# A change to a kernel

A Trainium2 kernel in raw Bass. Each change is traced through the code before it is run; then its result is given, and at the end why.

## The inputs

From the reference program:

~~~python
D_MODEL = 2048
BATCH = 1
SEQ = 256
DEPTH = 1
DEC_BATCH = 8
DEC_SEQ = 4
PAST_LEN = 2048
PAGE_SIZE = 128
D_MIX = D_MODEL
D_ATTN = D_MIX // 2
D_SSM = D_MIX - D_ATTN
HEAD_DIM = 64
N_HEADS = D_ATTN // HEAD_DIM
N_KV_HEADS = N_HEADS // 4
REP = N_HEADS // N_KV_HEADS
D_KV = N_KV_HEADS * HEAD_DIM
ROT_DIM = HEAD_DIM // 4
ROPE_THETA = 500000.0
WINDOW = 128
Q_BLOCK = 128
SSM_CH = 16
N_SSM_GROUPS = D_SSM // SSM_CH
SSM_STATE = 64
PROJ_COLS = D_ATTN + 2 * D_KV + D_SSM
N_EXPERT_GROUPS = 4
EXPERTS_PER_GROUP = 8
N_EXPERTS = N_EXPERT_GROUPS * EXPERTS_PER_GROUP
D_EXPERT = D_MODEL // 4
TOP_K_IN_GROUP = 2
DEEPNORM_ALPHA = (2.0 * DEPTH) ** 0.25
DEEPNORM_BETA = (8.0 * DEPTH) ** -0.25
LN_EPS = 1e-5
kernel_name = 'hymba_s5_swa_sink_hiermoe_deepnorm_adaln_step'
~~~

The reference program's inputs, by name, type and shape:

~~~text
x_prompt: float32 [1, 256, 2048]
x_sample: float32 [8, 4, 2048]
cache_k_win: float32 [1, 8, 128, 4, 64]
cache_v_win: float32 [1, 8, 128, 4, 64]
state_ssm_re: float32 [1, 8, 64, 64]
state_ssm_im: float32 [1, 8, 64, 64]
c_prompt: float32 [1, 2048]
c_sample: float32 [8, 2048]
ada_w: float32 [1, 2048, 12288]
ada_b: float32 [1, 12288]
w_in: float32 [1, 2048, 2560]
attn_sinks: float32 [1, 16]
ssm_lambda_re: float32 [1, 64, 64]
ssm_lambda_im: float32 [1, 64, 64]
ssm_log_step: float32 [1, 64]
ssm_b_re: float32 [1, 64, 64, 16]
ssm_b_im: float32 [1, 64, 64, 16]
ssm_c_re: float32 [1, 64, 16, 64]
ssm_c_im: float32 [1, 64, 16, 64]
ssm_d: float32 [1, 1024]
ssm_glu_w: float32 [1, 1024, 1024]
ssm_glu_b: float32 [1, 1024]
attn_norm_g: float32 [1, 1024]
ssm_norm_g: float32 [1, 1024]
w_out: float32 [1, 2048, 2048]
ln1_g: float32 [1, 2048]
ln1_b: float32 [1, 2048]
router_group_w: float32 [1, 2048, 4]
router_group_b: float32 [1, 4]
router_expert_w: float32 [1, 2048, 32]
router_expert_b: float32 [1, 32]
exp_w_gate: float32 [1, 32, 2048, 512]
exp_w_up: float32 [1, 32, 2048, 512]
exp_w_down: float32 [1, 32, 512, 2048]
ln2_g: float32 [1, 2048]
ln2_b: float32 [1, 2048]
~~~

## The kernel

This version passes the check below. Parts that the changes do not touch are left out, as marked.

~~~python
from contextlib import ExitStack
import numpy as np
import concourse.bass as bass
from concourse import mybir
F32 = mybir.dt.float32
I32 = mybir.dt.int32
ALU = mybir.AluOpType
ACT = mybir.ActivationFunctionType
AX = mybir.AxisListType
P = 128
D = 2048
KD = D // P
SEQ, NB, DS = 256, 8, 4
NS = NB * DS
T = SEQ + NS
# ... lines 16 to 20 left out
G, CH, ST = 64, 16, 64
NP = G // 2
E, EPG, NEG, FE = 32, 8, 4, 512
SLOTS = 64
XB = 2 * T // (SLOTS + 1)
NBLK = E + XB
FULL = 2 * T // SLOTS
EPS = 1e-5
ALPHA = 2.0 ** 0.25
BIG = 1e30
NO_ROW = 65536
Y_FILLED = 16 * NBLK * SLOTS // P
NROW = 9
# ... lines 34 to 39 stand in the diff
NPC = SEQ // QC
WARM = 5
LN_DONE = {"ln_in": 0, "ln2": 3}
TURN = [6.28125, float(np.float32(round((2 * np.pi - 6.28125) * 2 ** 20) / 2 ** 20))]
TURN.append(2 * np.pi - TURN[0] - TURN[1])
# ... lines 45 to 47 left out
R_P = R_J + NBLK
R_T = R_P + 1
R_W = R_T + T // SLOTS + 1
R_LTS = R_W + 1
# ... lines 52 to 58 stand in the diff
    c[:, C_ID:C_ID + P] = np.eye(P)
    c[:, C_ONE:C_ONE + P] = 1.0
    c[:, C_IOTA:C_IOTA + SLOTS] = np.arange(SLOTS)
    inv = (np.float32(500000.0) ** (-np.arange(8, dtype=np.float32) * np.float32(2.0) / np.float32(16))).astype(np.float32)
# ... lines 63 to 74 left out
    r[:, R_E:R_E + E] = np.arange(E)
# ... lines 76 to 79 left out
    r[:, R_J:R_J + NBLK] = np.arange(NBLK)
    r[:, R_P] = i
    r[:, R_W] = NO_ROW + 2 * (i % SLOTS) + i // SLOTS
    r[:, R_T:R_W] = [SLOTS * k + 1 for k in range(T // SLOTS + 1)]
# ... lines 84 to 93 left out
ADA_SSM = [[(2 + i // KD, i % KD) for i in range(4 * s, 4 * s + 4)] for s in range(8)]
# ... lines 95 to 98 left out
def chunk_plan():
    plan = [("adaq", 0, x) for x in range(8)]
    for j in range(1, 4):
        plan += [("adaq", j, x) for x in range(4)] + [("qkv", 3, j - 1)] + [("adaq", j, x) for x in range(4, 8)]
    plan += [("qkv", 3, 3)] + [("qkv", 4, j) for j in range(4)]
    plan += [("ada", v, k) for v, k in ADA_SSM[0]]
    for j in range(12):
        plan += [("qkv", QKV_ORDER[j // 4], j % 4)] + [("ada", v, k) for v, k in (ADA_SSM[j + 1] if j < 7 else [])]
    plan += [("glu", v, 0) for v in range(4)]
    plan += [("out", 0, 2), ("out", 0, 3)] + [("ada", v, k) for v, k in ADA_FIRST]
    for i in range(8):
        plan += ([("out", 1 + i // 2, 2 + i % 2)] if i < 6 else []) + [("ada", v, k) for v, k in ADA_UNIT[i]]
    plan += [("out", q, h) for q in range(4) for h in range(2)]
    return plan + [("ada", v, k) for v, k in ADA_LAST]
def pt_count(i):
    return sum(1 if u < NKV else 2 for u in range(i))
SHARED = {
# ... lines 116 to 145 left out
    "dr_ready": ("gx_ready", 5),
    "h2a_ready": ("sp_ready", 9),
    "y_all": ("rms_ready", 1),
    "lg_read": ("scale2_one", 1),
# ... lines 150 to 156 stand in the diff
def spread(ap, n):
    return ap.unsqueeze(len(ap.shape)).to_broadcast(list(ap.shape) + [n])
def spread_mid(ap, n):
    return ap.unsqueeze(1).to_broadcast([ap.shape[0], n, ap.shape[1]])
def build(nc, a, o, scratch):
    plan = chunk_plan()
    first = {}
    for n, c in enumerate(plan):
        first.setdefault(c, n)
    last_slot_uses = [len([n for n in range(len(plan)) if n % PRE_RING == s]) if s < PRE_RING else 0
                      for s in range(RING)]
    n_glu, n_out = first[("glu", 0, 0)], first[("out", 0, 2)]
    n_last = first[("ada",) + ADA_LAST[0]]
    slot_of = [PRE_RING + j if j < PRE_RING else (n_last + j) % PRE_RING for j in range(RING)]
    attn_dram, y_dram = scratch
# ... lines 172 to 189 stand in the diff
        sink = sb("sink", [P, NH])
        sinkc = sb("sinkc", [P, 1])
        mx, smx, nm, den, esink, rd = (sb(n, [P, 2, REP]) for n in ("mx", "smx", "nm", "den", "esink", "rd"))
        sden = sb("sden", [P, NB])
        smxx, ssmx, snm, sesink = (t[:, :, :].rearrange("p i r -> p (i r)") for t in (mx, smx, nm, esink))
        ssq, rms, srms = sb("ssq", [P, 3]), sb("rms", [P, 3]), sb("srms", [P, 3])
        ssq4 = sb("ssq4", [P, 2, NKV])
        cwt = sb("cwt", [P, 3, 2])
        rint = sb("rint", [1, I_N], I32)
# ... lines 199 to 209 stand in the diff
        tab = later[:, 8192:12288].rearrange("p (c q t) -> p c q t", c=2, q=NP)
        KC = BCf[:, 0:2048].rearrange("p (b d) -> p b d", b=NB)
        VC = BCf[:, 2048:4096].rearrange("p (b d) -> p b d", b=NB)
        kcT = later[:, 10240:12288].rearrange("p (b g w) -> p b g w", b=NB, g=2)
        UT = Hf[:, 3840:6144].rearrange("p (m r j) -> p m r j", m=8, r=QC)
        qkv = Xf[:, 0:3 * QKV].rearrange("p (b n) -> p b n", b=3)
        Pb = [Xf[:, 4608:5632].rearrange("p (h w) -> p h w", h=4), BCf[:, 2560:3584].rearrange("p (h w) -> p h w", h=4)]
        QS = Xf[:, 5632:6144].rearrange("p (b g r) -> p b g r", b=NB, g=2)
        crow = GEf[0:NROW, 0:2048]
        mod01 = Hf[:, 3840:4864].rearrange("p (v n) -> p v n", v=2)
        abT = Hf[:, 6048:6080].rearrange("p (k v q) -> p k v q", k=4, v=2)
        sum9 = Hf[:, 3072:3104]
        modT = Hf[:, 4864:5152].rearrange("p (v k r) -> p v k r", v=2, k=KD)
        QT = GEf[:, 0:8 * T].rearrange("p (i t) -> p i t", i=8)
        mask = GEf[:, 2304:2304 + M_N]
        PT = GEf[:, 2944:3968].rearrange("p (j h q) -> p j h q", j=2, h=4)
        KT = Hf[:, 3104:3680].rearrange("p (i t) -> p i t", i=2)
        BT = [BC[:, :, :, :], GEf[:, :].rearrange("p (r m n) -> p r m n", r=QC, m=8)]
        CA = later[:, 0:8192].rearrange("p (k c q n) -> p k c q n", k=QC, c=2, q=NP)
        CT = Xf[:, 0:2048].rearrange("p (c q n) -> p c q n", c=2, q=NP)
        sems = {}
        def S(name):
            name = SHARED[name][0] if name in SHARED else name
            if name not in sems:
                sems[name] = ctx.enter_context(nc.semaphore(name))
            return sems[name]
        landed = [S(f"landed{i}") for i in range(RING)]
        used = S("used")
# ... lines 238 to 246 left out
        ada = a["ada_w"][0].rearrange("(p k) n -> p k n", k=KD)
# ... lines 248 to 250 left out
        def load_chunks(sp, begin, end):
            for n in range(begin, min(end, len(plan))):
                kind, v, k = plan[n]
                slot = n % PRE_RING
                if n >= PRE_RING:
                    sp.wait_ge(used, n - PRE_RING + 1)
                dst = ring[:, slot, :]
                if kind == "ada":
                    src = ada[:, k, v * D:(v + 1) * D]
                elif kind == "adaq":
                    x, i = k // 4, k % 4
                    dst = dst.rearrange("p (k n) -> p k n", k=4)
                    src = ada[:, 4 * i:4 * i + 4, x * D + 512 * v:x * D + 512 * v + 512]
                elif kind == "qkv":
                    dst, src = dst.rearrange("p (k n) -> p k n", k=4), win[k][:, :, 512 * v:512 * v + 512]
                elif kind == "glu":
# ... lines 267 to 269 left out
                sp.dma_start(dst, src).then_inc(landed[slot], 16)
        def arrived(pe, n):
            pe.wait_ge(landed[n % PRE_RING], 16 * (n // PRE_RING + 1))
            return ring[:, n % PRE_RING, :]
        def ada_step(pe, v, k, b, k0=0, k1=KD - 1):
# ... lines 275 to 278 left out
            return mm.then_inc(used, 1)
# ... lines 280 to 297 left out
            nc.scalar.activation(st[0:n, b, 27:28], st[0:n, b, 26:27], ACT.Sqrt).then_inc(S("ln_std"), 1)
        def ln_sqrt(act, key):
            for b, n in BLK:
                ln_sqrt_of(act, key, b, n)
# ... lines 302 to 315 stand in the diff
        AB = [AB0, ABk[:, 0, :, :, :], ABk[:, 1, :, :, :], ABk[:, 2, :, :, :]]
        Cw = GEf[:, 2048:4096].rearrange("p (c m n) -> p c m n", c=2, m=8)
        tmpB = Hf[:, 0:2048].rearrange("p (i q n) -> p i q n", i=4, q=NP)
        Braw = Hf[:, 2048:3072].rearrange("p (c q n) -> p c q n", c=2, q=NP)
        pw = Hf[:, 5152:5408].rearrange("p (c k q) -> p c k q", c=2, k=QC)
        Gk = Hf[:, 5408:5664].rearrange("p (c k q) -> p c k q", c=2, k=QC)
        tq = Hf[:, 5664:6048].rearrange("p (i k q) -> p i k q", i=4, k=3)
        lam = later[0:NP, 10240:10496].rearrange("p (c n) -> p c n", c=2)
        lstep = later[0:NP, 10496:10498]
        dt2 = later[0:NP, 10498:10500]
        cw = later[0:NP, 8192:10240].rearrange("p (i n) -> p i n", i=16)
        srow = later[:, 10752:11264].rearrange("p (j c n) -> p j c n", j=2, c=2)
        vrow = later[0:32, 11264:11392]
        abrow = later[0:8, 11392:11904]
# ... lines 330 to 335 stand in the diff
        wide = MODf.rearrange("p (i n) -> p i n", i=2)
        q_part = Xf[0:NS, 4608:6144].rearrange("p (j n) -> p j n", j=3)
        Z = later[:, 6144:8448].rearrange("p (m t) -> p m t", m=8)
        gate = Hf[:, 3840:6144].rearrange("p (m t) -> p m t", m=8)
        zeros = Xf[:, 4096:4608]
        SR = later[:, 8448:8960].rearrange("p (c j n) -> p c j n", c=2, j=2)
        FR = later[0:64, 8960:9088]
        XA = [later[:, 0:2048], later[:, 2048:4096]]
        XAs = later[:, 4096:4608]
        GX, GXs = later[:, 6144:8192], later[:, 8192:8704]
        Ps = Hf[:, 0:1280].rearrange("p (b w) -> p b w", b=NB)
        PTc = Hf[:, 1280:2304].rearrange("p (b r) -> p b r", b=NB)
        PTn = Xf[0:NS, 4608:5632].rearrange("p (b r) -> p b r", b=NB)
        tmp = BCf[:, 0:1024].rearrange("p (i n) -> p i n", i=2)
        SP = BCf[:, 1024:1536]
        rs_row = Hf[0:1, 2704:2704 + SEQ + P]
        sq_out = BCf[:, 1536:1792]
        sum4 = BCf[:, 1792:1792 + NS]
        OS = BCf[:, 3584:4096].rearrange("p (b d) -> p b d", b=NB)
# ... lines 355 to 360 left out
        L = later
        g_q, b_q = L[:, 8704:9216], L[:, 9216:9728]
        dot, sq_junk, w_s = L[:, 9728:10752].rearrange("p (i n) -> p i n", i=2), L[:, 10752:11264], L[:, 11264:11776]
        R4 = BCf[:, 2048:2560]
        R4T = BCf[:, 1824:1888].rearrange("p (k r) -> p k r", k=KD)
        RW4 = BCf[0:4, 1888:1924]
        rw = BCf[:, 2560:2560 + 576].rearrange("p (k e) -> p k e", k=KD)
        rwg = BCf[:, 3136:3200].rearrange("p (k e) -> p k e", k=KD)
        rwe = BCf[:, 3200:3712].rearrange("p (k e) -> p k e", k=KD)
        rbias = BCf[:, 3712:3748]
        rc = BCf[:, 3748:3748 + R_LTS]
        Q4 = BCf[:, 3968:4096]
        LTS = MODf[:, 32:160]
        RT = Hf[:, 4608:4608 + 960].rearrange("p (i b e) -> p i b e", i=10, b=3)
        SC = Hf[:, 5568:5824].rearrange("p (b q r) -> p b q r", b=2, q=4)
        SCT = Hf[:, 5824:6080].rearrange("p (b t) -> p b t", b=2)
        zero72 = Hf[0:1, 5824:5896]
        SUM = Hf[:, 6080:6128].rearrange("p (b i q) -> p b i q", b=2, i=6)
        sm = Hf[:, 6128:6144]
        Ss, Shs = Xf[:, 4608:5120], Xf[:, 5120:5632]
        LG = Xf[:, 5632:5740].rearrange("p (b e) -> p b e", b=3)
        RK = Xf[:, 5740:5868].rearrange("p (b e) -> p b e", b=4)
# ... lines 383 to 388 stand in the diff
        E6 = stf[:, 0:12].rearrange("p (b i) -> p b i", b=2)
# ... lines 390 to 401 stand in the diff
        LAST_BANK = 7
        def mt_nth(i):
            return 6 if i == "samples" else i + 1 if i < 5 else i + 2
        def mt_count(i):
# ... lines 406 to 411 left out
        xT = BCf[:, 0:1024].rearrange("p (i k s) -> p i k s", i=2, k=4)
        SG = BCf[:, 1024:1536]
        AC = BCf[:, 1536:2048]
        aT = BCf[:, 2048:2304].rearrange("p (j s) -> p j s", j=4)
        sel = MODf[:, 1280:1472].rearrange("p (b s) -> p b s", b=3)
        YS = BCf[:, 2560:3584].rearrange("p (j n) -> p j n", j=2)
        hi = slice(64, 128)
        row_edge = MODf[:, 1024:1024 + 2 * E]
        edge_sign, edge_past = MODf[:, 1088:1088 + 2 * E], MODf[:, 1152:1152 + 2 * E]
        row_at, row_valid = MODf[:, 1216:1217], MODf[:, 1217:1218]
        def y_cols(q):
            at = q % 2 * 2 + q // 2
            return slice(512 * at, 512 * at + 512)
        def expert_loops(eng, body, start=0):
            with eng.Fori(start, start + FULL) as it:
                body(it)
            extra = eng.value_load(rint[0:1, I_EXTRA:I_EXTRA + 1], min_val=0, max_val=NBLK - FULL)
            with eng.Fori(start + FULL, start + NBLK) as it:
                with eng.If(extra > it - (start + FULL)):
                    body(it)
                    eng.nop()
                eng.nop()
            eng.nop()
            return extra
        g2_q, b2_q = X[:, 2, 512:1024], X[:, 2, 1024:1536]
        def moe_pool(pool):
            n = first[("out", 3, 1)]
            pool.wait_ge(landed[n % PRE_RING], 16 * (n // PRE_RING + 1))
            for r in range(0, NBLK * SLOTS, P):
# ... lines 441 to 454 stand in the diff
            sp.wait_ge(S("rint_ready"), since("rint_ready") + 4)
# ... lines 456 to 463 stand in the diff
        def moe_dve(dve, rows_done, go, count, xe, end_of, first_of, behind, both, product, lg, gm, m1, m2):
            V = nc.vector
            def select(it):
                for b, n in BLK:
# ... lines 468 to 475 left out
                V.tensor_scalar(slot_f[:, :, :], slot_f[:, :, :], float(SLOTS), None, ALU.subtract)\
                 .then_inc(S("sel_ready"), 1)
                dve.wait_ge(S("sel_ready"), it + 1)
# ... lines 479 to 484 left out
            def rows_of(e):
# ... lines 486 to 488 left out
                V.tensor_scalar(row_valid, row_valid, -float(NO_ROW), row_at, ALU.mult, ALU.add).then_inc(S("row_found"), 1)
# ... lines 490 to 492 left out
            def body(e):
# ... lines 494 to 500 left out
                dve.wait_ge(used, len(plan) + (e + 1) * RING)
# ... lines 502 to 505 left out
            dve.nop().then_inc(S("ys_dve"), 1)
# ... lines 507 to 509 left out
            some, wide, number = xk[:, :, 0], xk[:, :, 1], rc[:, R_E:R_E + E]
            key, key_at, to_first, first, end, named = (RT[:, i, j, :] for i, j in
                                                        ((3, 0), (3, 1), (3, 2), (8, 0), (8, 1), (8, 2)))
            own, spare = RT[0:E, 5, 0:2, :], RT[0:E, 5, 2, :]
            go(V.memset(xk[:, 0, 1:2], 0.0))
            go(V.tensor_tensor_scan(key_at, ones[:, 0:E], wide, 0.0, ALU.mult, ALU.add))
            go(V.scalar_tensor_tensor(out=key_at, in0=key_at, scalar=WIDE_STEP, in1=number, op0=ALU.mult, op1=ALU.subtract))
            go(V.scalar_tensor_tensor(out=key_at, in0=key_at, scalar=WIDE_FROM, in1=wide, op0=ALU.add, op1=ALU.mult))
            go(V.tensor_tensor(key, key_at, number, ALU.add), V.tensor_tensor(named, some, number, ALU.mult))
            go(V.scalar_tensor_tensor(out=spare, in0=ident[0:E, 0:E], scalar=1.0, in1=key[0:E, :],
                                      op0=ALU.mult, op1=ALU.mult, accum_out=xf[0:E, 3:4]))
            go(*[V.scalar_tensor_tensor(out=RT[0:E, 4, i, :], in0=key[0:E, :], scalar=xf[0:E, 3:4], in1=n[0:E, :],
                                        op0=ALU.is_lt, op1=ALU.mult, accum_out=xf[0:E, 4 + i:5 + i])
                 for i, n in enumerate((xe, some))])
            V.tensor_tensor(own, spread_mid(ident[0:E, 0:E], 2), spread(xf[0:E, 4:6], E), ALU.mult)\
             .then_inc(S("own_ready"), 1)
            dve.wait_ge(S("order_ps"), 1)
            go(V.tensor_copy(first, bank[:, 3, ORDER_AT:ORDER_AT + E]))
            go(V.tensor_tensor(to_first, first, first_of, ALU.subtract), V.tensor_tensor(end, first, xe, ALU.add),
               V.tensor_scalar(row_edge[:, 0:E], first, 2.0 * SLOTS, float(NO_ROW), ALU.mult, ALU.add))
            go(V.scalar_tensor_tensor(out=row_edge[:, E:], in0=count, scalar=2.0, in1=row_edge[:, 0:E],
                                      op0=ALU.mult, op1=ALU.add))
            rows_out(0)
            at, place = rc[0:NBLK, R_P:R_P + 1], bank[0:NBLK, 3, ORDER_AT + E:ORDER_AT + 2 * E]
            for i, (upto, op, part) in enumerate(((end[0:NBLK, :], ALU.is_le, some), (place, ALU.is_equal, named),
                                                  (place, ALU.is_lt, xe))):
                dve_chain.tick(V.scalar_tensor_tensor(out=RT[0:NBLK, 4, i, :], in0=upto, scalar=at, in1=part[0:NBLK, :],
                                                      op0=op, op1=ALU.mult, accum_out=xf[0:NBLK, i:i + 1]))
            go(V.tensor_scalar(behind[0:1, 0:1], end_of[0:1, E - 1:E], float(FULL), None, ALU.subtract),
               V.tensor_reduce(behind[0:1, 1:2].unsqueeze(2), some[0:1, :].unsqueeze(1), AX.X, ALU.add))
            V.nop().then_inc(S("xf_ready"), 1)
# ... lines 541 to 550 stand in the diff
            go(V.scalar_tensor_tensor(out=slot_f[:, :, :], in0=moved, scalar=float(SLOTS), in1=slot_f[:, :, :],
                                      op0=ALU.mult, op1=ALU.add))
            go(V.tensor_scalar(rsm[:, 6, 0, 0:2], slot_f[:, 2, :], 4.0, rc[:, R_Q:R_Q + 1], ALU.mult, ALU.add),
               V.tensor_scalar(rsm[:, 6, 1:3, 0:2], slot_f[:, 0:2, :], float(SLOTS), None, ALU.add),
               V.tensor_copy(row_at, rc[:, R_W:R_W + 1]),
               V.memset(edge_sign[:, 0:E], 1.0), V.memset(edge_sign[:, E:], -1.0))
            go(V.tensor_copy(slot_i[:, 0:2, :], rsm[:, 6, 1:3, 0:2]), V.tensor_copy(slot_i[:, 2, :], rsm[:, 6, 0, 0:2]))
            select(1)
            dve.wait_ge(used, len(plan))
            V.tensor_tensor(MOD[:, 3, :], bank[:, LAST_BANK, :], MOD[:, 3, :], ALU.add).then_inc(S("mod_ready"), 1)
            V.tensor_tensor(rsm[:, 1, :, :], lg, gm.to_broadcast([P, 3, NEG]), ALU.subtract).then_inc(S("lg_sub"), 1)
            V.tensor_tensor(m2, m2, m1, ALU.subtract).then_inc(S("lg_sub"), 1)
            dve.wait_ge(S("lg_exp"), 2)
            gv = rsm[:, 4, :, 0:1]
            go(V.tensor_reduce(gv, rsm[:, 1, :, :], AX.X, ALU.add))
            go(V.reciprocal(gv, gv), V.tensor_scalar(rsm[:, 5, :, 0:1], m2, 1.0, None, ALU.add))
# ... lines 567 to 575 stand in the diff
                                                      op0=ALU.subtract, op1=ALU.mult))
                dve_chain.settle(dve)
                V.scalar_tensor_tensor(out=x, in0=x, scalar=stf[:, 24 + b:25 + b], in1=GE[:, 1, :],
                                       op0=ALU.mult, op1=ALU.add).then_inc(S("x1_ready"), 1)
            dve.wait_ge(S("rint_ready"), since("rint_ready") + 4)
            expert_loops(dve, body)
            tail_dve(dve)
        def moe_act(act):
# ... lines 584 to 589 left out
            def body(e):
                rows_out(e + 1)
                act.wait_ge(used, len(plan) + e * RING + 8)
# ... lines 593 to 596 left out
                act.wait_ge(used, len(plan) + (e + 1) * RING)
                act.wait_ge(S("y_written"), Y_FILLED + 16 * e)
                nc.scalar.copy(YS[:, 0, :], bank[:, 4, :]).then_inc(S("ys_act"), 1)
            act.nop().then_inc(S("ys_act"), 1)
            rows_out(0)
            turned_out(0)
            act.wait_ge(S("lg_sub"), 1)
            nc.scalar.activation(rsm[:, 1, :, :], rsm[:, 1, :, :], ACT.Exp).then_inc(S("lg_exp"), 1)
            act.wait_ge(S("lg_sub"), 2)
# ... lines 606 to 611 stand in the diff
            tail_act(act)
        def moe_pe(pe):
            def gather_first(it):
                pe.wait_ge(S("sel_ready"), it + 1)
# ... lines 616 to 620 left out
                pe.matmul(bank[:, 3, ORDER_AT:ORDER_AT + 2 * E], ones[0:E, :],
                          RT[0:E, 5, 0:2, :].rearrange("p i e -> p (i e)"), start=True, stop=True)\
# ... lines 623 to 635 left out
            def turn(it):
                pe.wait_ge(S("rows_ready"), 2 * it + 2)
                for i in range(2):
                    for k in range(4):
                        mm = pe.transpose(bank[:, i, P * k:P * k + P], XG[:, i, k:512:4], ident)
                mm.then_inc(S("turn_ps"), 1)
            def body(e):
                place = pe.value_load(rint[0:1, bass.ds(e + I_PLACE, 1)], min_val=0, max_val=E - 1)
                pe.wait_ge(S("xg_ready"), 2 * e + 2)
                pe.wait_ge(S("sel_ready"), e + 2)
                for k in range(KD):
# ... lines 647 to 649 left out
                    elif k == 4:
                        gather_rows(1, 0)
                    elif k == 8:
                        gather_rows(1, 1)
                    elif k == 12:
                        gather_samples()
# ... lines 656 to 662 stand in the diff
                                       ring[:, at, 512 * (k % 4):512 * (k % 4) + 512], start=(k == 0), stop=(k == KD - 1))
                        if k % 4 == 3:
                            mm.then_inc(used, 1)
                turn(e + 1)
                pe.wait_ge(S("rint_ready"), since("rint_ready") + 4)
                pe.wait_ge(S("act_ready"), e + 1)
                for j in range(4):
                    mm = pe.transpose(bank[:, 3, SLOTS * j:SLOTS * j + SLOTS], AC[hi, j:FE:4], ident[hi, 64:128])
# ... lines 671 to 674 left out
                for j in range(4):
                    at = slot_of[8 + j]
                    pe.wait_ge(landed[at], 16 * (last_slot_uses[at] + 1) + 16 * place)
                    for c in range(4):
                        mm = pe.matmul(bank[64 * (c % 2):64 * (c % 2) + 64, 4 + c // 2, :], aT[:, j, :],
                                       ring[:, at, 512 * c:512 * c + 512], start=(j == 0), stop=(j == 3))
                    mm.then_inc(used, 1)
# ... lines 682 to 684 left out
            for i in range(3):
                mm = pe.matmul(bank[0:1, 3, NBLK * i:NBLK * i + NBLK], xf[0:NBLK, i:i + 1], ident[0:NBLK, 0:NBLK],
                               start=True, stop=True)
            mm.then_inc(S("xf_ps"), 1)
            pe.wait_ge(S("rint_ready"), since("rint_ready") + 4)
            expert_loops(pe, body)
            tail_pe(pe)
        Y = ring[:, 0:6, :].rearrange("p (b i) d -> p b i d", i=2)
# ... lines 693 to 698 left out
        def tail_pool(pool):
            pool.wait_ge(S("y_all"), since("y_all") + 1)
            for b in F_ORDER:
                for i in range(2):
                    rows = y_dram[:, :] if b < 2 else y_dram.rearrange("s (q n) -> (s q) n", q=4)
                    pool.indirect_dma_start(Y[:, b, i, :] if b < 2 else Yq[i], None, rows,
                                            bass.IndirectOffsetOnAxis(ap=slot_i[:, b, i:i + 1], axis=0))\
                        .then_inc(S(f"y_in{b}"), 16)
            pool.wait_ge(S("x1_ready"), 2)
            pool.dma_start(GE[:, 0, :], a["ln2_g"].to_broadcast([P, D])).then_inc(S("ln2_in"), 16)
            pool.dma_start(GE[:, 1, :], a["ln2_b"].to_broadcast([P, D])).then_inc(S("ln2_in"), 16)
# ... lines 710 to 713 left out
        def tail_sp(sp):
            sp.wait_ge(S("smp_out"), 1)
# ... lines 716 to 718 left out
            for b in range(2):
                for h in range(2):
                    c = slice(h * D // 2, (h + 1) * D // 2)
                    sp.wait_ge(S("x_out"), 2 * b + h + 1)
                    sp.dma_start(o["y_prompt"][0, P * b:P * b + P, c], X[:, b, c]).then_inc(S("out_done"), 16)
            for j in range(RING):
                sp.wait_ge(landed[j], 16 * (last_slot_uses[j] + E))
            sp.wait_ge(S("out_done"), 128)
        def tail_pe(pe):
# ... lines 728 to 737 left out
            pe.wait_ge(S("dw_ready"), 6)
# ... lines 739 to 770 left out
        def tail_dve(dve):
            V = nc.vector
            def go(i):
                dve_chain.tick(i)
                dve_chain.settle(dve)
            def add(n, y, at, gain, x, total):
                dve.wait_ge(S("y_ps"), n)
                go(V.tensor_tensor(y, bank[:, at, :], gain, ALU.mult))
# ... lines 779 to 784 left out
            def moments(b):
# ... lines 786 to 788 left out
                go(V.tensor_scalar(m[:, 0:2], m[:, 0:2], 1.0 / D, None, ALU.mult))
                go(V.tensor_tensor(m[:, 2:3], m[:, 0:1], m[:, 0:1], ALU.mult))
                V.scalar_tensor_tensor(out=m[:, 3:4], in0=m[:, 1:2], scalar=EPS, in1=m[:, 2:3],
                                       op0=ALU.add, op1=ALU.subtract).then_inc(S("ln_var"), 1)
            def norm(b):
                m = M2[:, b, :]
                dve.wait_ge(S("ln_std"), LN_DONE["ln2"] + 2 + b)
                go(V.reciprocal(m[:, 5:6], m[:, 4:5]))
                for h in range(2):
                    c = slice(h * D // 2, (h + 1) * D // 2)
                    x = X[:, b, c]
# ... lines 800 to 805 stand in the diff
            dve.wait_ge(S("smp_mom"), 1)
            go(V.tensor_scalar(mq[:, 24:26], bank[:, 7, 0:2], 1.0 / D, None, ALU.mult))
            V.tensor_tensor(mq[:, 23:24], mq[:, 24:25], mq[:, 24:25], ALU.mult).then_inc(S("mom_read"), 1)
            dve.wait_ge(S("mom_read"), 1)
            V.scalar_tensor_tensor(out=mq[:, 26:27], in0=mq[:, 25:26], scalar=EPS, in1=mq[:, 23:24],
                                   op0=ALU.add, op1=ALU.subtract).then_inc(S("ln_var"), 1)
# ... lines 812 to 816 left out
            go(V.scalar_tensor_tensor(out=xq, in0=xq, scalar=mq[:, 24:25], in1=g2_q, op0=ALU.subtract, op1=ALU.mult))
# ... lines 818 to 822 left out
        with nc.Block() as block:
            @block.sync
            def _(sp):
                load_chunks(sp, 0, n_glu + 5)
                sp.wait_ge(S("turned"), TURNS_Q0)
                for c, s in ((0, "re"), (1, "im")):
                    sp.dma_start(o["ssm_%s_prompt" % s].rearrange("o b (q h) n -> (o b q) (h n)", h=2), FR[32 * c:32 * c + 32, :])\
                      .then_inc(S("state_out"), 16)
                    sp.dma_start(o["ssm_%s_sample" % s][0].rearrange("(j b) (q h) n -> (b q) j (h n)", j=2, h=2), SR[:, c, :, :])\
                      .then_inc(S("state_out"), 16)
                load_chunks(sp, n_glu + 5, len(plan))
                sp.wait_ge(S("z_squared"), since("z_squared") + 16)
                sp.wait_ge(S("dots_done"), since("dots_done") + 8)
                sp.wait_ge(S("smp_x1"), since("smp_x1") + 1)
                for j in range(PRE_RING):
                    if j == PRE_RING - 1:
                        sp.wait_ge(S("smp_sq"), since("smp_sq") + 2)
                    load_expert_chunk(sp, 0, j)
                for j in range(PRE_RING, RING):
                    sp.wait_ge(used, n_last + j - PRE_RING + 1)
                    load_expert_chunk(sp, 0, j)
                moe_sp(sp)
            def u_out(copy, m):
                src = bank[:, m, 0:T]
                copy(UT[:, m, :, NSC:NC], src[:, 0:SEQ].rearrange("p (j r) -> p r j", r=QC)).then_inc(S("u_ready"), 1)
                copy(UT[:, m, :, 0:NSC], src[:, SEQ:T].rearrange("p (j r) -> p r j", r=QC)).then_inc(S("u_ready"), 1)
            @block.gpsimd
            def _(pool):
# ... lines 851 to 856 left out
                pool.dma_start(abrow, a["ada_b"][0, 0:2 * D].rearrange("(r n) -> r n", r=8)).then_inc(S("vec_in"), 16)
# ... lines 858 to 876 left out
                pool.wait_ge(used, first[("qkv", 4, 0)] + 1)
# ... lines 878 to 925 left out
                for g in range(2):
                    for r in range(REP):
                        nc.gpsimd.tensor_copy(QS[:, :, g, 4 * r:4 * r + 4],
                                              QT[:, 4 * g + r, SEQ:T].rearrange("p (b t) -> p b t", b=NB))\
                            .then_inc(S("qs_ready"), 1)
# ... lines 931 to 951 left out
                pool.dma_start(GEf[:, 0:D], a["ln1_g"].to_broadcast([P, D])).then_inc(S("ln1_in"), 16)
                pool.dma_start(GEf[:, D:2 * D], a["ln1_b"].to_broadcast([P, D])).then_inc(S("ln1_in"), 16)
# ... lines 954 to 957 left out
                pool.dma_start(rbias[:, NEG:], a["router_expert_b"].to_broadcast([P, E])).then_inc(S("rw_in"), 16)
# ... lines 959 to 967 left out
            def _(act):
# ... lines 969 to 990 left out
                def mod_in(j, v):
                    act.wait_ge(used, first[("adaq", j, 4 * v + 3)] + 1)
# ... lines 993 to 1018 left out
                for half in range(2):
                    act.wait_ge(used, first[("qkv", 3 + half, 3)] + 1)
# ... lines 1021 to 1027 left out
                def qkv_out(x):
                    c = QKV_ORDER[x]
                    act.wait_ge(used, first[("qkv", c, 3)] + 1)
# ... lines 1031 to 1070 left out
                def glu_gate(m):
                    if m % 2:
                        act.wait_ge(used, first[("glu", m // 2, 0)] + 1)
# ... lines 1074 to 1098 left out
                def parts_out(q):
                    if q < 7:
                        act.wait_ge(used, out_done(q))
# ... lines 1102 to 1164 left out
                def copied(n, dst, src):
# ... lines 1166 to 1226 left out
            def _(dve):
# ... lines 1228 to 1370 left out
                def go(*ins):
                    for i in ins:
                        dve_chain.tick(i)
                    dve_chain.settle(dve)
                def ca_part(i, k):
# ... lines 1376 to 1382 left out
                    V.tensor_tensor(di, di, w[1], ALU.subtract).then_inc(S("ca_ready"), 1)
# ... lines 1384 to 1415 left out
                for half in range(2):
                    dve.wait_ge(used, first[("qkv", 3 + half, 3)] + 1)
# ... lines 1418 to 1470 left out
                def rope(x):
                    lo, nh = ((DA, 4), (0, 8), (512, 8))[x]
                    dve.wait_ge(S("q_part_used"), x + 1)
                    for b, n in BLK:
# ... lines 1475 to 1482 left out
                        V.tensor_tensor(x1, w[0], w[1], ALU.subtract).then_inc(S("rope_ready"), 1)
# ... lines 1484 to 1496 left out
                def mod_out(v, b, k1=KD - 1):
                    dve.wait_ge(S("adab2_in"), 64)
                    dve.wait_ge(used, first[("ada", v, k1)] + 1)
# ... lines 1500 to 1540 left out
                V.tensor_tensor(sum4, sum4, ident[:, 96:128], ALU.add).then_inc(S("sum4_ready"), 1)
# ... lines 1542 to 1591 left out
                def blocks_out(q):
                    cols = slice(512 * q, 512 * q + 512)
                    dve.wait_ge(used, out_done(q))
# ... lines 1595 to 1689 left out
                for q in (4, 5, 6):
                    dve.wait_ge(used, out_done(q))
# ... lines 1692 to 1697 left out
                def moments(at, n, x):
# ... lines 1699 to 1701 left out
                    V.scalar_tensor_tensor(out=sm[:, at + 3:at + 4], in0=sm[:, at + 1:at + 2], scalar=EPS,
                                           in1=sm[:, at + 2:at + 3], op0=ALU.add, op1=ALU.subtract).then_inc(S("ms_ready"), 1)
# ... lines 1704 to 1709 left out
                dve.wait_ge(used, out_done(7))
# ... lines 1711 to 1727 left out
                stt(stf[:, 62:64], e_z2, EPS, v2(0), ALU.add, ALU.subtract).then_inc(S("ms_ready"), 1)
# ... lines 1729 to 1801 left out
                xe, end_of, first_of, behind = (xt[:, i, :] for i in range(4))
# ... lines 1803 to 1816 left out
            def _(pe):
# ... lines 1818 to 1823 left out
                def ada_quarter(j, v, i):
# ... lines 1825 to 1830 left out
                    mm.then_inc(used, 1)
# ... lines 1832 to 1841 left out
                def u_part(half, j):
# ... lines 1843 to 1848 left out
                    mm.then_inc(used, 1)
# ... lines 1850 to 1974 left out
                for s in range(12):
# ... lines 1976 to 1986 left out
                    mm.then_inc(used, 1)
# ... lines 1988 to 2013 left out
                def glu_part(m):
# ... lines 2015 to 2024 left out
                    mm.then_inc(used if m % 2 else S("glu_ps"), 1)
# ... lines 2026 to 2032 left out
                pe.wait_ge(S("qs_ready"), 8)
# ... lines 2034 to 2062 left out
                def project(q, half):
# ... lines 2064 to 2073 left out
                    mm.then_inc(used, 1)
# ... lines 2075 to 2261 left out
                for h in range(2):
# ... lines 2263 to 2265 left out
                    mm.then_inc(used, 1)
# ... lines 2267 to 2345 left out
~~~

## The check

Each version is built for the chip and then run in the instruction-level simulator with its race detector on. The run must end, and the outputs must be finite and agree with the reference within bounds. A version can fail by a data race, a semaphore race, a deadlock, NaN or inf, wrong values, a read of memory that it has not written, or a refusal by the build. The simulator fills memory that was never written with NaN and refuses most reads of bytes that still belong to an earlier tile.

## Change 1, to the kernel above

~~~diff
--- before.py
+++ after.py
@@ -34,6 +34,8 @@
 WIDE_FROM, WIDE_STEP = 4.5, 6.0
 PRE_RING = 6
 RING = 12
+STAGED = 4
+STAGE_AT = [14, 15, 12, 13]
 QC = 4
 NC = T // QC
 NSC = NS // QC
@@ -52,7 +54,8 @@
 R_N = R_LTS + P
 M_PREV, M_SELF, M_CACHE, M_NEW, M_N = 0, 128, 256, 384, 640
 I_EXTRA, I_PLACE, I_LIST, I_FIRST = 0, 1, 1 + NBLK, 1 + 2 * NBLK
-I_LIVE, I_N = I_FIRST + E, I_FIRST + E + 1
+I_LIVE, I_STEP = I_FIRST + E, I_FIRST + E + 1
+I_N = I_STEP + NBLK
 def constants():
     c = np.zeros((P, C_N), np.float32)
     i = np.arange(P)
@@ -150,7 +153,7 @@
     "xf_ready": ("q4_ready", 1),
     "rint_ready": ("msq_ready", 2),
     "slots_ready": ("sel_ready", 3),
-    "x_first": ("sel_ready", 4),
+    "copied": ("qs_ready", 8),
 }
 def since(name):
     return SHARED[name][1]
@@ -172,18 +175,18 @@
     with ExitStack() as ctx:
         def sb(name, shape, dt=F32):
             return ctx.enter_context(nc.sbuf_tensor(name, shape, dt))
-        ring = sb("ring", [P, RING, 2048])
+        slots = sb("slots", [P, RING * 2048 + 2 * D + KD * T])
+        ring = slots[:, 0:(RING + STAGED) * 2048].rearrange("p (s n) -> p s n", n=2048)
+        GE = slots[:, RING * 2048:RING * 2048 + 2 * D].rearrange("p (i n) -> p i n", i=2)
+        MT = slots[:, RING * 2048 + 2 * D:].rearrange("p (k t) -> p k t", k=KD)
         X = sb("X", [P, 3, D])
         H = sb("H", [P, 3, D])
-        MT = sb("MT", [P, KD, T])
         MOD = sb("MOD", [P, 4, 512])
-        GE = sb("GE", [P, 2, D])
         BC = sb("BC", [P, 4, 8, P])
         con = sb("con", [P, C_N])
         cT = sb("cT", [P, KD, 32])
         st = sb("st", [P, 3, 32])
         vT = sb("vT", [P, 32])
-        HF = sb("HF", [P, 2, NP])
         slot_f = sb("slot_f", [P, 3, 2])
         slot_i = sb("slot_i", [P, 3, 2], I32)
         y_row = sb("y_row", [P, 1], I32)
@@ -199,11 +202,11 @@
         bank = ctx.enter_context(nc.psum_tensor("bank", [P, 8, 512], F32))
         ident = con[:, C_ID:C_ID + P]
         ones = con[:, C_ONE:C_ONE + P]
-        later = ring[:, 6:12, :].rearrange("p a b -> p (a b)")
+        later = slots[:, 6 * 2048:12 * 2048]
         Hf = H[:, :, :].rearrange("p a b -> p (a b)")
         Xf = X[:, :, :].rearrange("p a b -> p (a b)")
         MODf = MOD[:, :, :].rearrange("p a b -> p (a b)")
-        GEf = GE[:, :, :].rearrange("p a b -> p (a b)")
+        GEf = slots[:, RING * 2048:RING * 2048 + 2 * D]
         BCf = BC[:, :, :, :].rearrange("p a b c -> p (a b c)")
         co = Hf[:, 3616:3616 + 7 * NP].rearrange("p (i q) -> p i q", i=7)
         H0 = Hf[:, 3104:3616].rearrange("p (c b q) -> p c b q", c=2, b=NB)
@@ -302,14 +305,14 @@
         def ln_scale(dst, src, b, n):
             return nc.vector.tensor_scalar(dst[0:n, b, :], src[0:n, b, :], st[0:n, b, 24:25], st[0:n, b, 28:29],
                                            ALU.subtract, ALU.mult)
-        def load_expert_chunk(sp, e, j, live=None):
+        def load_expert_chunk(sp, e, j, live=None, at=None):
             if j < 8:
                 w = a["exp_w_up" if j % 2 else "exp_w_gate"][0].rearrange("e (q p k) f -> e q p (k f)", q=4, k=4)
                 src = w[bass.ds(e, 1), j // 2, :, :]
             else:
                 w = a["exp_w_down"][0].rearrange("e (p j) d -> e p (j d)", j=4)
                 src = w[bass.ds(e, 1), :, D * (j - 8):D * (j - 8) + D]
-            sp.dma_start(ring[:, slot_of[j], :], src.rearrange("o p n -> (o p) n"),
+            sp.dma_start(ring[:, slot_of[j] if at is None else at, :], src.rearrange("o p n -> (o p) n"),
                          cond=live).then_inc(landed[slot_of[j]], 16)
         AB0 = Xf[:, 2048:4096].rearrange("p (c q n) -> p c q n", c=2, q=NP)
         ABk = later[:, 0:6144].rearrange("p (k c q n) -> p k c q n", k=3, c=2, q=NP)
@@ -330,6 +333,7 @@
         MAG, COS, SIN, CR, CI, AR, AI, TH, RR, R2, T1, T2, T3, DEN, A1, KK = range(16)
         KT4 = Hf[:, 0:1024].rearrange("p (m k n) -> p m k n", m=8, k=QC)
         h_buf = Hf[:, 1024:1024 + 4 * QC * (NC + 1)].rearrange("p (b c q j) -> p b c q j", b=2, c=2, q=4)
+        HF = Hf[:, 2960:2960 + 2 * NP].rearrange("p (c q) -> p c q", c=2)
         HS = Hf[:, 2192:2704].rearrange("p (c b q) -> p c b q", c=2, b=NB)
         rope_w = Hf[:, 2704:2960].rearrange("p (i h d) -> p i h d", i=4, d=8)
         R = MODf.rearrange("p (i q t) -> p i q t", i=8, q=4)
@@ -383,6 +387,7 @@
         rsm = Xf[:, 5868:5964].rearrange("p (i b c) -> p i b c", i=8, b=3)
         xt = Xf[:, 5964:6092].rearrange("p (i e) -> p i e", i=4)
         xf = Xf[:, 6092:6092 + NBLK]
+        places = Hf[0:1, 5472:5472 + NBLK]
         xk = Hf[:, 4704:4704 + 160].rearrange("p (e k) -> p e k", k=5)
         kc = MODf[:, 0:16]
         stf = st[:, :, :].rearrange("p b c -> p (b c)")
@@ -390,12 +395,11 @@
         rho = stf[:, 28:30]
         ssum = stf[:, 80:84]
         xs, hs_q = X[:, 2, 0:512], H[:, 2, 0:512]
-        MTf = MT[:, :, :].rearrange("p k t -> p (k t)")
+        MTf = slots[:, RING * 2048 + 2 * D:]
         zT = MTf[:, 2304:3328].rearrange("p (b k t) -> p b k t", b=2, k=4)
         hT = MTf[:, 3328:3840].rearrange("p (q k t) -> p q k t", q=4, k=4)
         G2, G2s = MTf[:, 0:2048], MTf[:, 2048:2560]
-        DW = MTf[:, 2560:3328].rearrange("p (b i n) -> p b i n", b=3, i=2)
-        DR = MTf[:, 3840:3968]
+        DW = BCf[:, 0:768].rearrange("p (b i n) -> p b i n", b=3, i=2)
         S_BANK, L_BANK = 2, 3
         ORDER_AT = 256
         H2_BANKS = [0, 1, 4, 5, 6, 2, 0, 4]
@@ -441,14 +445,24 @@
                 pool.dma_start(y_dram[r:r + P, :].rearrange("p (i n) -> p i n", i=4), spread_mid(con[:, 0:512], 4))\
                     .then_inc(S("y_written"), 16)
             def body(e):
-                pool.wait_ge(S("rint_ready"), since("rint_ready") + 4)
+                step = pool.value_load(rint[0:1, bass.ds(e + (I_STEP - 1), 1)], min_val=0, max_val=1)
+                place = pool.value_load(rint[0:1, bass.ds(e + I_PLACE, 1)], min_val=0, max_val=E - 1)
+                for j in range(STAGED):
+                    at = slot_of[j]
+                    pool.wait_ge(used, len(plan) + (e - 1) * RING + j + 1)
+                    pool.wait_ge(landed[at], 16 * (last_slot_uses[at] + 1) + 16 * place)
+                    pool.nop()
+                    nc.gpsimd.tensor_copy(ring[:, at:at + 1, :], ring[:, bass.ds(step * (STAGE_AT[j] - at) + at, 1), :])\
+                        .then_inc(S("copied"), 1)
                 pool.wait_ge(S("y_row"), e)
                 pool.indirect_dma_start(y_dram.rearrange("r (c n) -> (r c) n", c=2),
                                         bass.IndirectOffsetOnAxis(ap=y_row[:, :], axis=0),
                                         YS[:, :, :].rearrange("p j n -> p (j n)"), None,
                                         bounds_check=2 * NBLK * SLOTS - 1, oob_is_err=False)\
                     .then_inc(S("y_written"), 16)
-            pool.wait_ge(S("rint_ready"), since("rint_ready") + 4)
+            for _ in range(STAGED):
+                pool.nop().then_inc(S("copied"), 1)
+            pool.wait_ge(S("rint_ready"), since("rint_ready") + 5)
             expert_loops(pool, body, 1)
             tail_pool(pool)
         def moe_sp(sp):
@@ -456,8 +470,14 @@
             live = sp.value_load(rint[0:1, I_LIVE:I_LIVE + 1], min_val=1, max_val=E)
             with sp.Fori(1, E) as e:
                 first = sp.value_load(rint[0:1, bass.ds(e + I_FIRST, 1)], min_val=1, max_val=NBLK - 1)
+                before = sp.value_load(rint[0:1, bass.ds(e + (I_FIRST - 1), 1)], min_val=0, max_val=NBLK - 1)
                 expert = sp.value_load(rint[0:1, bass.ds(e + I_LIST, 1)], min_val=0, max_val=E - 1)
-                for j in range(RING):
+                for j in range(STAGED):
+                    sp.wait_ge(S("copied"), since("copied") + before * STAGED + j + 1)
+                    if STAGE_AT[j] < RING + 2:
+                        sp.wait_ge(S("x1_ready"), 2)
+                    load_expert_chunk(sp, expert, j, live > e, STAGE_AT[j])
+                for j in range(STAGED, RING):
                     sp.wait_ge(used, len(plan) + (first - 1) * RING + j + 1)
                     load_expert_chunk(sp, expert, j, live > e)
             tail_sp(sp)
@@ -541,10 +561,13 @@
             turned_out(0)
             dve.wait_ge(S("xf_ps"), since("xf_ps") + 1)
             V.tensor_copy(rint[0:1, I_EXTRA:I_EXTRA + 1], behind[0:1, 0:1]).then_inc(S("rint_ready"), 1)
-            V.tensor_copy(rint[0:1, I_LIVE:I_N], behind[0:1, 1:2]).then_inc(S("rint_ready"), 1)
+            V.tensor_copy(rint[0:1, I_LIVE:I_STEP], behind[0:1, 1:2]).then_inc(S("rint_ready"), 1)
             V.tensor_scalar(rint[0:1, I_PLACE:I_FIRST], bank[0:1, 3, 0:2 * NBLK], E - 1.0, None, ALU.min)\
              .then_inc(S("rint_ready"), 1)
             V.tensor_copy(rint[0:1, I_FIRST:I_LIVE], bank[0:1, 3, 2 * NBLK:2 * NBLK + E]).then_inc(S("rint_ready"), 1)
+            go(V.tensor_scalar(places, bank[0:1, 3, 0:NBLK], E - 1.0, None, ALU.min))
+            V.tensor_tensor(rint[0:1, I_STEP:I_STEP + NBLK - 1], places[:, 1:], places[:, 0:NBLK - 1], ALU.subtract)\
+             .then_inc(S("rint_ready"), 1)
             go(V.tensor_tensor(product, both, to_first.unsqueeze(1).unsqueeze(1).to_broadcast([P, 2, 3, E]), ALU.mult))
             moved = rsm[:, 7, :, 0:2]
             go(V.tensor_reduce(moved.rearrange("p b i -> p i b").unsqueeze(3), product, AX.X, ALU.add))
@@ -567,9 +590,6 @@
             go(V.reciprocal(rsm[:, 5, :, 0:1], rsm[:, 5, :, 0:1]))
             go(V.tensor_tensor(cwt[:, :, 0:1], gv, rsm[:, 5, :, 0:1], ALU.mult))
             go(V.tensor_tensor(cwt[:, :, 1:2], cwt[:, :, 0:1], m2, ALU.mult))
-            for b in range(3):
-                for i in range(2):
-                    V.tensor_scalar(DW[:, b, i, :], ident, cwt[:, b, i:i + 1], None, ALU.mult).then_inc(S("dw_ready"), 1)
             for b in range(2):
                 x = X[:, b, :]
                 dve_chain.tick(V.scalar_tensor_tensor(out=x, in0=x, scalar=E6[:, b, 0:1], in1=GE[:, 0, :],
@@ -606,6 +626,7 @@
             nc.scalar.activation(rsm[:, 3, :, 0:1], rsm[:, 3, :, 0:1], ACT.Exp).then_inc(S("lg_exp"), 1)
             act.wait_ge(S("rint_ready"), since("rint_ready") + 4)
             extra = expert_loops(act, body)
+            act.wait_ge(S("copied"), STAGED * (extra + FULL) + since("copied") + STAGED)
             act.wait_ge(S("y_written"), 16 * (extra + FULL) + Y_FILLED)
             act.nop().then_inc(S("y_all"), 1)
             nc.scalar.activation(srms[:, 0:1], rms[:, 0:1], ACT.Sqrt)
@@ -656,7 +677,10 @@
                     for i in range(2):
                         j = 2 * (k // 4) + i
                         at = slot_of[j]
-                        if k % 4 == 0:
+                        if k % 4 == 0 and j < STAGED:
+                            pe.wait_ge(landed[at], 16 * (last_slot_uses[at] + 1))
+                            pe.wait_ge(S("copied"), since("copied") + e * STAGED + j + 1)
+                        elif k % 4 == 0:
                             pe.wait_ge(landed[at], 16 * (last_slot_uses[at] + 1) + 16 * place)
                         q = k // 4
                         mm = pe.matmul(bank[64 * i:64 * i + 64, 2, :], xT[:, q // 2, k % 4, 64 * (q % 2):64 * (q % 2) + 64],
@@ -800,6 +824,9 @@
                     go(V.scalar_tensor_tensor(out=x, in0=x, scalar=m[:, 0:1], in1=GE[:, 0, c], op0=ALU.subtract, op1=ALU.mult))
                     V.scalar_tensor_tensor(out=x, in0=x, scalar=m[:, 5:6], in1=GE[:, 1, c], op0=ALU.mult, op1=ALU.add)\
                      .then_inc(S("x_out"), 1)
+            for b in range(3):
+                for i in range(2):
+                    V.tensor_scalar(DW[:, b, i, :], ident, cwt[:, b, i:i + 1], None, ALU.mult).then_inc(S("dw_ready"), 1)
             dve.wait_ge(S("g2_ready"), 5)
             add(1, Yq[0], 7, G2s, xq, mq[:, 16:17])
             sums(0)
~~~

### Trace

1. Hunks in order.
- Constants: STAGED=4, STAGE_AT=[14,15,12,13]; rint grows by the NBLK-long I_STEP table.
- SHARED: "x_first" goes; "copied" rides on qs_ready from 8.
- Memory: ring, GE and MT become views of one tensor `slots`. The ring view spans 16 slots. HF moves to Hf 2960:3024; `places` at Hf 5472:5512; DW moves to BCf 0:768; DR goes.
- load_expert_chunk: takes a destination `at`, but still increments `landed[slot_of[j]]`.
- Pool: per block, four copies from stage or self into the ring, each incrementing copied; four nops first.
- SP: chunks 0..3 go to the stage slots, gated by copied and, for j=2,3, by x1_ready.
- DVE: a fifth rint_ready increment; DW is written in the tail.
- ACT: waits on copied before y_all.
- PE: chunks 0..3 wait on landed's base and on copied.

2. Sizes. T=288, NBLK=32+8=40, FULL=9. `slots` is 24576+4096+4608=33280 floats per partition, the sum of the three old tensors. Slots 12 and 13 are columns 24576:28672, exactly GE; slots 14 and 15 are MTf 0:4096. The ring view ends at 32768, inside the tensor. rint grows 160 bytes and HF's 256 bytes go, so space does not grow.

3. Step table. DVE clamps bank row 3 into `places`, settles through go, then writes 39 differences at I_STEP..I_STEP+38. Block e reads I_STEP+e-1. For e=1 that is places[1]-places[0]; for e=39 it is the last written entry. Only e=40 would read the unwritten one, which needs 40 blocks in total, the extreme of 32 experts all live. I_LIVE:I_STEP still leaves one element for the scalar. Pool waits for `since("rint_ready") + 5`, so it has the table; the others need only the first four writes.

4. Pool copy. Is its operand legal? Both sides are SBUF, fp32, [P,1,2048]. With step 0 the source is `at` itself; with step 1 it is STAGE_AT[j]. Before writing, Pool waits for used >= len(plan)+(e-1)*12+j+1. PE increments used at k%4==3 for i=0, then i=1, so chunk j's count is j+1. The old weights are finished with when the copy starts, and PE's wait `since("copied") + e * STAGED + j + 1` covers its end: 13+j for e=1, where the nops supplied 9..12. That closes the ring slot reuse.

5. Could the nops satisfy the earlier qs_ready wait of 8? There are 2*4=8 tensor_copy increments. The nops follow Pool's wait on landed for ("out",3,1), whose load waits on PE's used well past QS. The early wait is therefore over, and this sharing is ordered.

6. Reuse of a stage slot. For expert e, SP waits for copied >= 8+4*before+j+1, with before = first[e-1]. A middle case: before=5 means 8+20+j+1, which is exactly the copy of chunk j into block 5. That copy was the last read of the staged bytes, and it waited for their landing. For e>=2 only one staged load per j is in flight.

7. End of the loop. Pool runs e=1..total. At e=total, place is the live count, clamped to 31; the step may be 1 and the copy moves stale but written bytes. The dead expert's load is skipped by `cond=live` yet should count, as SP's final wait on 16*(last_slot_uses+E) needs. ACT then waits for 4*total+8+4, which is the last copy, before y_all. A dead expert with before=total needs at most 8+4*total+4, which is available. No cycle appears: staged loads for e are issued before Pool needs them, and x1_ready comes before DVE's loop.

8. First trip of the staging loop, e=1. before = first[0] = 0, so the wait is copied >= 9+j. Who supplies 9..12? Not a copy: `for _ in range(STAGED): pool.nop().then_inc(S("copied"), 1)`. In `moe_pool`, Pool reaches it after waiting only on landed[n % PRE_RING], one of slots 0..5, and issuing the y_dram fill. SP itself waits on rint_ready, which DVE increments after the order and xf matmuls.

9. What is outstanding on landed[6..9] then? slot_of[j] = 6+j for j<6. SP has issued `load_expert_chunk(sp, 0, j)` for j=0..3 into slots 6..9, adding 16 to landed[6+j]. last_slot_uses is 0 for these slots. Next, for e=1, it issues the load to slot 14 with `.then_inc(landed[slot_of[j]], 16)`: landed[6] again. Does anything wait for the first load in between? Before the change SP waited for used >= len(plan)+(first-1)*12+j+1, meaning PE had consumed block 0's chunk and so had passed landed[6]>=16. That wait now stands only for j>=4. The printed moe_sp contains no replacement, and neither Pool's nops nor rint_ready follows a wait on landed[6..9]. For j=2,3 x1_ready is added, a DVE event that in the printed code involves no expert weight.

10. Consequence. PE's block 0 waits `pe.wait_ge(landed[at], 16 * (last_slot_uses[at] + 1))`, which is 16. Two DMAs, expert 0 into slot 6 and expert 1 into slot 14, may each be adding up to 16. The Trainium skill's page on DMA says that completion is not FIFO per issuing engine, and that two DMAs in flight on one semaphore can pass a threshold with the later one's increments while earlier data is still missing. Hence the wait for 16 can be met by mixed increments, and PE may read slot 6 before it is whole. PE's other wait, copied>=9+j, is from the nops and adds nothing. For e=1 Pool waits for 32, the full total, so only block 0 is exposed. Issuing both from SP does not order them.

11. DW at BCf 0:768 overlaps xT at 0:1024. DVE writes DW right after its loop, with its last visible wait on used. PE's last body also runs turn(e+1), and ACT may copy into xT. Whether that copy is ordered before DVE's tail lies in left-out lines, so this stays open.

12. HF at Hf 2960:3024 lies clear of h_buf (ends 2192), HS, rope_w (ends 2960) and sum9 (3072). It overlaps rs_row (2704:3088) on partition 0 and Braw 2048:3072. Their lifetimes are in left-out lines. Stage slots 14 and 15 cover zT and part of hT: SP's waits on smp_x1 and rint_ready come late, but the last readers are not printed. `places` sits at Hf 5472, inside RT's span 4608:5568; index (5472-4608)/96 = 9, and the RT entries used in the printed code are 3, 4, 5 and 8.

13. Weighing. The lost order between expert 0's and expert 1's loads on landed[6..9] follows from printed lines and exists on every schedule; the overlaps of steps 11 and 12 are only possible. The fault is a wait that different DMAs' increments can meet, first met at PE's block 0. The forecast is a semaphore race. The remaining doubt is whether hidden code or timing orders those loads.

Verdict before the run: it fails with a semaphore race (chance of passing: 27 in 100).

### Result

The version failed with a semaphore race.

~~~text
SemaphoreRace: PE (I-6503) waits for semaphore $106 landed6 >= 16, which can be met by SP (I-326) (incremented it to 16) and also by SP (I-422) (incremented it to 32): on hardware the wait may pass after either.
~~~

## Trying a fix

Steps 9 and 10 found this: SP (I-326) is expert 0's load, which brings landed6 to 16; SP (I-422) is expert 1's staged load, which brings it to 32; PE's block 0 waits for 16. The increment to 32 must follow the first load's completion, likewise on landed7, landed8 and landed9.

~~~diff
--- before.py
+++ after.py
@@ -469,4 +469,6 @@
             sp.wait_ge(S("rint_ready"), since("rint_ready") + 4)
             live = sp.value_load(rint[0:1, I_LIVE:I_LIVE + 1], min_val=1, max_val=E)
+            for j in range(STAGED):
+                sp.wait_ge(landed[slot_of[j]], 16 * (last_slot_uses[slot_of[j]] + 1))
             with sp.Fori(1, E) as e:
                 first = sp.value_load(rint[0:1, bass.ds(e + I_FIRST, 1)], min_val=1, max_val=NBLK - 1)
~~~

SP now issues expert 1's staged loads only after expert 0's four have landed, so the increment to 32 is ordered after those that PE counts. Later trips are held by copied, whose copy waited for the previous total. The four loads are already issued, so the waits add no cycle and no memory. The doubt is a second fault hidden so far, above all DW over xT or a stage slot over MT, whose last accesses lie in left-out lines. Chance of passing: 80 in 100.

The patched version passed the check.

The run confirms that four SP waits before the loop close the race, and it found no second fault with DW and the stage slots unchanged; the patched version was not run on a chip. The patch cures the fault. It gives up the overlap of expert 0's first four landings with expert 1's loads. The cause's "must follow the first load's completion" is too narrow: following PE's wait would also be safe.

## Why change 1 failed

For a wait for at least a count of DMA increments, an uncounted increment is safe only when ordered after the wait or after the increments it counted. Before the change, SP's wait on `used` gave the first order, since PE passes its landed wait before using a chunk. The Trainium skill's DMA page says the threshold can pass before the earlier data has landed; PE could then read slot 6 early. Chip harm was not run.

The trace in hindsight. Steps 8 to 10 decided it: the nops satisfy SP's first copied waits, so nothing orders the second increment after the first load's landing or after PE's wait.

Step 10 is false in "For e=1 Pool waits for 32, the full total, so only block 0 is exposed". Pool's wait is 16+16*place, and place is 0 when expert 0 has a second block, so Pool then waits for 16 and is exposed too. Step 12 is false in "part of hT": slots 14 and 15 are MTf 0:4096, and hT is 3328:3840, all of it. Step 7 is false in "At e=total, place is the live count, clamped to 31" when total is 40: `I_PLACE + 40` is `I_LIST`, so Pool then reads the list's first entry. The patch changes neither this nor the unwritten step entry that step 3 names for e=40.

Steps 11 and 12 rested on left-out lines. The patched version keeps the positions of DW, HF and `places`, and the check passed it, so those overlaps caused no failure in that run.

To carry over. When a load is redirected to a staging buffer but keeps its old landing semaphore, and its wait moves to a new counter, check what supplies that counter's first values. As long as the landing wait counts only the previous load, each first load must still be ordered after the previous load's landing or after the wait that counts it; priming nops alone do not give that order.
